# A change to a kernel

A Trainium2 kernel in Tile. Each change is traced through the code before it is run; then its result is given, and at the end why.

## The inputs

From the reference program:

~~~python
D_MODEL = 1024
BATCH = 1
SEQ = 512
DEPTH = 2
HEAD_DIM = 64
A_GROUPS = ((128, 1), (512, 4), (2048, 16))
A_HEADS_PER_GROUP = 4
A_HEADS = A_HEADS_PER_GROUP * len(A_GROUPS)
A_WIDTH = A_HEADS * HEAD_DIM
B_HEADS = D_MODEL // HEAD_DIM
B_WIDTH = B_HEADS * HEAD_DIM
N_A = DEPTH // 2
N_B = DEPTH - N_A
D_FF = 2816
CONV_W = 3
ROPE_DIM = HEAD_DIM // 4
ROPE_THETA = 500000.0
BLK = 128
EPS = 1e-6
NEG = -1e30
kernel_name = "yoco_dilated_fox_convffn_trunk"
_drawn_inputs = setup_inputs
def setup_inputs(seed: int = 0) -> dict:
    key = jax.random.key(seed)
    ks = jax.random.split(key, 14)
    def nrm(k, shape, fan_in):
        return jax.random.normal(k, shape, jnp.float32) * fan_in ** -0.5
    return {
        "x": jax.random.normal(ks[0], (BATCH, SEQ, D_MODEL), jnp.float32),
        "norm_gains": 1.0 + 0.05 * jax.random.normal(ks[1], (DEPTH, 4, D_MODEL), jnp.float32),
        "w_qkv_a": nrm(ks[2], (N_A, D_MODEL, 3 * A_WIDTH), D_MODEL),
        "w_o_a": nrm(ks[3], (N_A, A_WIDTH, D_MODEL), A_WIDTH),
        "w_q_b": nrm(ks[4], (N_B, D_MODEL, B_WIDTH), D_MODEL),
        "w_o_b": nrm(ks[5], (N_B, B_WIDTH, D_MODEL), B_WIDTH),
        "kv_norm": 1.0 + 0.05 * jax.random.normal(ks[6], (D_MODEL,), jnp.float32),
        "w_kvf": nrm(ks[7], (D_MODEL, 2 * B_WIDTH + B_HEADS), D_MODEL),
        "b_f": 3.0 + 0.5 * jax.random.normal(ks[8], (B_HEADS,), jnp.float32),
        "w_up": nrm(ks[9], (DEPTH, D_MODEL, 2 * D_FF), D_MODEL),
        "conv_w": nrm(ks[10], (DEPTH, CONV_W, 2 * D_FF), CONV_W),
        "conv_b": 0.01 * jax.random.normal(ks[11], (DEPTH, 2 * D_FF), jnp.float32),
        "w_down": nrm(ks[12], (DEPTH, D_FF, D_MODEL), D_FF),
    }
def setup_inputs(seed=0):
    import zlib
    import numpy as np
    out = dict(_drawn_inputs(seed))
    spreads = {}
    factors = {'conv_b': 4.734}
    for name, (base, spread) in spreads.items():
        noise = np.random.default_rng([zlib.crc32(name.encode()), seed]).standard_normal(out[name].shape)
        drawn = base * np.exp(spread * noise) if base else spread * noise
        out[name] = __import__('jax').numpy.asarray(drawn.astype(out[name].dtype))
    for name, factor in factors.items():
        out[name] = (out[name] * factor).astype(out[name].dtype)
    return out
~~~

## The kernel

This version passes the check below.

~~~python
from contextlib import ExitStack
import concourse.bass as bass
import concourse.tile as tile
from concourse import mybir
from concourse.masks import make_identity
from concourse._compat import with_exitstack
F32 = mybir.dt.float32
F32R = mybir.dt.float32r
BF16 = mybir.dt.bfloat16
AF = mybir.ActivationFunctionType
ALU = mybir.AluOpType
D = 1024
T = 512
NB = 4
KD = D // 128
HD = 64
DFF = 2816
NF = DFF // 128
EPS = 1e-6
NEG = -1e30
BIG = 3.0e38
class Weights:
    def __init__(self, nc, raw_pool, new_pair, pieces):
        self.nc, self.raw_pool, self.new_pair, self.pieces = nc, raw_pool, new_pair, pieces
        self.ahead, self.ahead_dma = 4, 2
        self.raw, self.ready = {}, {}
        self.n_dma = self.n_split = self.n_get = 0
    def load(self, n):
        while self.n_dma < min(n, len(self.pieces)):
            raw = self.raw_pool.tile([128, 1024], F32, tag="wraw", name="wraw")
            for dst, src in self.pieces[self.n_dma](raw):
                self.nc.sync.dma_start(dst, src)
            self.raw[self.n_dma] = raw
            self.n_dma += 1
    def split(self, n):
        while self.n_split < min(n, len(self.pieces)):
            self.load(self.n_split + 1 + self.ahead_dma)
            raw = self.raw.pop(self.n_split)
            pair = self.new_pair()
            self.nc.scalar.copy(pair[:, 0], raw)
            self.nc.vector.tensor_tensor(pair[:, 1], raw, pair[:, 0].bitcast(F32), ALU.subtract)
            self.ready[self.n_split] = (pair[:, 0], pair[:, 1])
            self.n_split += 1
    def get(self):
        self.n_get += 1
        self.split(self.n_get + self.ahead - 1)
        return self.ready.pop(self.n_get - 1)
@with_exitstack
def trunk_kernel(ctx, tc, x, norm_gains, w_qkv_a, w_o_a, w_q_b, w_o_b, kv_norm, w_kvf, b_f,
                 w_up, conv_w, conv_b, w_down, rope, out):
    nc = tc.nc
    act, dve, pool, pe, sp = nc.scalar, nc.vector, nc.gpsimd, nc.tensor, nc.sync
    cst = ctx.enter_context(tc.tile_pool(name="cst", bufs=1))
    p8 = ctx.enter_context(tc.tile_pool(name="p8", bufs=17))
    pw = ctx.enter_context(tc.tile_pool(name="pw", bufs=3))
    p4 = ctx.enter_context(tc.tile_pool(name="p4", bufs=6))
    p2 = ctx.enter_context(tc.tile_pool(name="p2", bufs=6))
    sml = ctx.enter_context(tc.tile_pool(name="sml", bufs=6))
    psp = ctx.enter_context(tc.tile_pool(name="psp", bufs=8, space=bass.MemoryType.PSUM))
    def t8(shape, dt=F32, name="t8"):
        return p8.tile(shape, dt, tag="t8", name=name)
    def t4(shape, dt=F32, name="t4"):
        return p4.tile(shape, dt, tag="t4", name=name)
    def t2(shape, dt=F32, name="t2"):
        return p2.tile(shape, dt, tag="t2", name=name)
    def bank(shape, name="bank"):
        return psp.tile(shape, F32, tag="ps", name=name)
    def small(n, name):
        return sml.tile([128, n], F32, tag=name, name=name)
    xv, outv = x[0], out[0]
    def cols(w, k0, nk, c0, nc_):
        return w[k0 * 128:(k0 + nk) * 128, c0:c0 + nc_].rearrange("(k p) c -> p k c", p=128)
    wqkv = w_qkv_a[0]
    pieces = []
    def add(f):
        pieces.append(f)
    for g in range(3):
        for s in range(4):
            def f(raw, g=g, s=s):
                v = raw.rearrange("p (k c) -> p k c", k=2)
                return [(v[:, :, 0:256], cols(wqkv, 2 * s, 2, g * 256, 256)),
                        (v[:, :, 256:512], cols(wqkv, 2 * s, 2, 768 + g * 256, 256))]
            add(f)
    for g in range(3):
        for s in range(2):
            add(lambda raw, g=g, s=s: [(raw.rearrange("p (k c) -> p k c", k=4),
                                        cols(wqkv, 4 * s, 4, 1536 + g * 256, 256))])
    def add_rows(w, n):
        for kc in range(n):
            add(lambda raw, kc=kc: [(raw, w[kc * 128:(kc + 1) * 128, :])])
    def add_cols(w, c):
        add(lambda raw, c=c: [(raw.rearrange("p (k c) -> p k c", k=8), cols(w, 0, 8, c, 128))])
    def add_ffn(l):
        for c in range(NF):
            add_cols(w_up[l], c * 128)
            add_cols(w_up[l], DFF + c * 128)
        add_rows(w_down[l], NF)
    add_rows(w_o_a[0], 6)
    add_ffn(0)
    for c in range(8):
        add_cols(w_kvf, c * 128)
    for hf in range(2):
        for s in range(4):
            add(lambda raw, hf=hf, s=s: [(raw.rearrange("p (k c) -> p k c", k=2),
                                          cols(w_kvf, 2 * s, 2, 1024 + hf * 512, 512))])
    for c in range(8):
        add_cols(w_q_b[0], c * 128)
    add_rows(w_o_b[0], 8)
    add_ffn(1)
    W = Weights(nc, pw, lambda: t8([128, 2, 1024], F32R, name="w"), pieces)
    ctx.enter_context(tc.manual_schedule())
    h = cst.tile([128, NB, D], F32, name="h")
    def load_x(b):
        sp.dma_start(h[:, b, :], xv[b * 128:(b + 1) * 128, :])
    def load_gain(src, name):
        t = t4([128, D], name=name)
        sp.dma_start(t, bass.AP(tensor=src.tensor, offset=src.offset, ap=[[0, 128], [1, D]]))
        return t
    load_x(0)
    W.load(1)
    gain_next = load_gain(norm_gains[0, 0], "gain00")
    W.load(2)
    load_x(1)
    W.load(3)
    rp = t4([128, 8, 32], name="rope")
    sp.dma_start(rp, rope)
    ident = cst.tile([128, 128], F32, name="ident")
    make_identity(nc, ident)
    eps_t = cst.tile([128, 1], F32, name="eps_t")
    dve.memset(eps_t, EPS)
    mask0 = cst.tile([128, 256], F32, name="mask0")
    mask2 = cst.tile([128, 128], F32, name="mask2")
    pool.memset(mask0, 0.0)
    pool.affine_select(mask0[:, 0:128], mask0[:, 0:128], pattern=[[1, 128]], compare_op=ALU.is_ge,
                       fill=NEG, base=0, channel_multiplier=-1)
    pool.affine_select(mask0[:, 128:256], mask0[:, 128:256], pattern=[[-1, 128]], compare_op=ALU.is_ge,
                       fill=NEG, base=0, channel_multiplier=1)
    same = cst.tile([128, 4], F32, name="same")
    dve.tensor_reduce(same, ident.rearrange("p (a c) -> p c a", c=4), axis=mybir.AxisListType.X, op=ALU.add)
    dve.tensor_scalar(same, same, -NEG, NEG, ALU.mult, ALU.add)
    dve.tensor_tensor(mask2.rearrange("p (a c) -> p a c", c=4),
                      mask0[:, 128:256].rearrange("p (a c) -> p a c", c=4),
                      same[:, None, :].to_broadcast([128, 32, 4]), ALU.add)
    sel = cst.tile([4, 4, HD], F32, name="sel")
    pool.memset(sel, 1.0)
    pool.affine_select(sel, sel, pattern=[[-1, 4], [0, HD]], compare_op=ALU.is_equal,
                       fill=0.0, base=0, channel_multiplier=1)
    def mm3(o, ah, al, bh, bl, first, last):
        pe.matmul(o, ah, bh, start=first, stop=False)
        pe.matmul(o, ah, bl, start=False, stop=False)
        pe.matmul(o, al, bh, start=False, stop=last)
    def rstd_of(src, eps_bias):
        sd = small(1, "sd")
        if eps_bias:
            act.activation(sd, src, AF.Sqrt, bias=eps_t)
        else:
            act.activation(sd, src, AF.Sqrt)
        r = small(1, "rs")
        dve.reciprocal(r, sd)
        return r
    def rstd_h(b):
        ss = small(1, "s1")
        junk = t2([128, D], BF16, name="junk")
        act.activation(junk, h[:, b, :], AF.Square, scale=1.0 / 32, accum_out=ss)
        return rstd_of(ss, True)
    H2 = (slice(0, 512), slice(512, 1024))
    def normed(b, r, gain):
        xn = t4([128, D], name="xn")
        for s in H2:
            dve.scalar_tensor_tensor(xn[:, s], h[:, b, s], r, gain[:, s], ALU.mult, ALU.mult)
        return xn
    class Mix:
        def __init__(self, gain):
            self.gain, self.st = gain, {}
        def half(self, b, hf, o):
            if hf == 0:
                self.st[b] = (small(2, "ss"), t4([128, D], name="mix"))
            ss, m = self.st[b]
            junk = t2([128, 512], BF16, name="junk")
            act.activation(junk, o, AF.Square, scale=1.0 / 32, accum_out=ss[:, hf:hf + 1])
            dve.tensor_tensor(m[:, H2[hf]], o, self.gain[:, H2[hf]], ALU.mult)
        def add(self, b):
            ss, m = self.st.pop(b)
            v = small(1, "vr")
            dve.tensor_scalar(v, ss[:, 0:1], ss[:, 1:2], EPS, ALU.add, ALU.add)
            r = rstd_of(v, False)
            dve.scalar_tensor_tensor(h[:, b, :], m, r, h[:, b, :], ALU.mult, ALU.add)
    def new_xT(name):
        hi = [t8([128, 4, T], F32R, name=f"{name}h{i}") for i in range(2)]
        lo = [t8([128, 4, T], F32R, name=f"{name}l{i}") for i in range(2)]
        return hi, lo
    def transpose_in(b, xn, xT):
        for i in range(2):
            pt = bank([128, 4, 128], name="xt_ps")
            for k in range(4):
                pe.transpose(pt[:, k, :], xn[:, (4 * i + k) * 128:(4 * i + k + 1) * 128], ident)
            s = slice(b * 128, b * 128 + 128)
            hi, lo = xT[0][i], xT[1][i]
            act.copy(hi[:, :, s], pt)
            dve.tensor_tensor(lo[:, :, s], pt, hi[:, :, s].bitcast(F32), ALU.subtract)
    def xs(xT, kc, s):
        return xT[0][kc // 4][:, kc % 4, s], xT[1][kc // 4][:, kc % 4, s]
    def feat_mm(w, xT, o, s):
        wh, wl = (t.rearrange("p (k c) -> p k c", k=8) for t in w)
        for kc in range(KD):
            bh, bl = xs(xT, kc, s)
            mm3(o[:, s], wh[:, kc, :], wl[:, kc, :], bh, bl, kc == 0, kc == KD - 1)
    ALL, LO, HI = slice(0, 512), slice(0, 256), slice(256, 512)
    def proj_out(KC, R, get_act, bd, ahead):
        banks = [[bank([128, 512], name="acc") for _ in range(2)] for _ in range(NB)]
        def step(kc, w, b, hf):
            ah, al = get_act(kc)
            s = slice(b * 128, b * 128 + 128)
            mm3(banks[b][hf], ah[:, s], al[:, s], w[0][:, H2[hf]], w[1][:, H2[hf]], kc == 0, kc == KC - 1)
        for kc in range(KC - R):
            w = W.get()
            for b in range(NB):
                for hf in range(2):
                    step(kc, w, b, hf)
        ws = []
        for b in range(NB):
            for hf in range(2):
                for i in range(R):
                    if b == 0 and hf == 0:
                        W.ahead = ahead + R - i
                        ws.append(W.get())
                    step(KC - R + i, ws[i], b, hf)
                bd.half(b, hf, banks[b][hf])
        W.ahead = 4
    class Boundary:
        def __init__(self, gain_mix, gain_next, name):
            self.mix, self.gain_next, self.name = Mix(gain_mix), gain_next, name
            self.xn, self.r = {}, {}
            self.xT = None
        def half(self, b, hf, o):
            self.mix.half(b, hf, o)
            if hf == 0:
                if b >= 2:
                    self.transpose(b - 2)
                if b >= 1:
                    self.norm(b - 1)
            else:
                self.mix.add(b)
        def norm(self, b):
            self.r[b] = rstd_h(b)
            self.xn[b] = normed(b, self.r[b], self.gain_next)
        def transpose(self, b):
            if self.xT is None:
                self.xT = new_xT(self.name)
            transpose_in(b, self.xn.pop(b), self.xT)
    class Final:
        def __init__(self, gain_mix):
            self.mix = Mix(gain_mix)
        def half(self, b, hf, o):
            self.mix.half(b, hf, o)
            if hf:
                self.mix.add(b)
                sp.dma_start(outv[b * 128:(b + 1) * 128, :], h[:, b, :])
    def first_products(bd, n):
        bd.norm(3)
        outs = [bank([128, T], name="first") for _ in range(n)]
        ws = []
        for i, o in enumerate(outs):
            ws.append(W.get())
            feat_mm(ws[i], bd.xT, o, LO)
            if i == 0:
                bd.transpose(2)
            if i == 2:
                bd.transpose(3)
        for w, o in zip(ws, outs):
            feat_mm(w, bd.xT, o, HI)
        return outs
    def load_conv(l):
        rows = t2([44, 4, 128], name="cv_rows")
        for j in range(3):
            sp.dma_start(rows[:, j, :], conv_w[l, j].rearrange("(c p) -> c p", p=128))
        sp.dma_start(rows[:, 3, :], conv_b[l].rearrange("(c p) -> c p", p=128))
        pc = bank([128, 4, 44], name="cv_ps")
        for j in range(4):
            pe.transpose(pc[:, j, :], rows[:, j, :], ident[:44, :44])
        cp = sml.tile([128, 4, 44], F32, tag="conv", name="conv", bufs=2)
        dve.tensor_copy(cp, pc)
        return cp
    def ffn(bd, cp, nxt, ahead):
        hT = [None] * 6
        hs = {}
        def prep(j):
            if j < NF // 2:
                hs[j] = t = t8([128, 2, 2, T], F32R, name="hs")
                src = hT[j // 2][:, 2 * (j % 2):2 * (j % 2) + 2, :]
                act.copy(t[:, 0], src)
                dve.tensor_tensor(t[:, 1], src, t[:, 0].bitcast(F32), ALU.subtract)
        def get_act(kc):
            if kc % 2 == 0 and kc // 2 + 1 not in hs:
                prep(kc // 2 + 1)
            return hs[kc // 2][:, 0, kc % 2], hs[kc // 2][:, 1, kc % 2]
        def post(c, banks):
            bb = t4([128, 2, T], name="bb")
            for s, ch in ((0, c), (1, NF + c)):
                ps = banks[s]
                act.activation(bb[:, s, :], ps, AF.Identity, bias=cp[:, 3, ch:ch + 1], scale=cp[:, 2, ch:ch + 1])
                dve.scalar_tensor_tensor(bb[:, s, 1:], ps[:, :T - 1], cp[:, 1, ch:ch + 1], bb[:, s, 1:],
                                         ALU.mult, ALU.add)
                dve.scalar_tensor_tensor(bb[:, s, 2:], ps[:, :T - 2], cp[:, 0, ch:ch + 1], bb[:, s, 2:],
                                         ALU.mult, ALU.add)
            act.activation(bb[:, 0, :], bb[:, 0, :], AF.Gelu_apprx_tanh)
            if c % 4 == 0:
                hT[c // 4] = t8([128, 4, T], name=f"hT{c // 4}")
            pool.tensor_tensor(hT[c // 4][:, c % 4, :], bb[:, 0, :], bb[:, 1, :], ALU.mult)
        first = first_products(bd, 4)
        post(0, first[0:2])
        post(1, first[2:4])
        for c in range(2, NF):
            if c == NF - 1:
                prep(0)
                prep(1)
            banks = []
            for s in range(2):
                o = bank([128, T], name="up")
                feat_mm(W.get(), bd.xT, o, ALL)
                banks.append(o)
            post(c, banks)
        proj_out(NF, 4, get_act, nxt, ahead)
    st = t4([128, 12, 36], name="stat")
    pool.memset(st, 0.0)
    xT = new_xT("xa")
    xn = {}
    def tok(t, g, b):
        if g == 0:
            return t[:, b * 128:(b + 1) * 128]
        return t.rearrange("p (l r) -> p r l", r=4)[:, b, :]
    def ax(g, b, kc):
        return tok(xT[0][kc // 4][:, kc % 4, :], g, b), tok(xT[1][kc // 4][:, kc % 4, :], g, b)
    qks, qkT, PT, V = {}, {}, {}, {}
    def qk_post(g, b, o):
        qk = t2([128, 8, HD], name="qk")
        act.copy(qk.rearrange("p a d -> p (a d)"), o)
        tu = t2([128, 2, 8, 16], name="tu")
        rb = 4 * min(g, 1) + b
        c2 = rp[:, rb, None, 0:16].to_broadcast([128, 8, 16])
        s_lo = rp[:, rb, None, 16:24].to_broadcast([128, 8, 8])
        s_hi = rp[:, rb, None, 24:32].to_broadcast([128, 8, 8])
        pool.tensor_tensor(tu[:, 0], qk[:, :, 0:16], c2, ALU.mult)
        pool.tensor_tensor(tu[:, 1, :, 0:8], qk[:, :, 8:16], s_lo, ALU.mult)
        pool.tensor_tensor(tu[:, 1, :, 8:16], qk[:, :, 0:8], s_hi, ALU.mult)
        pool.tensor_tensor(qk[:, :, 0:16], tu[:, 0], tu[:, 1], ALU.add)
        qks[g, b] = qk
    def qk_transpose(g, b):
        qk = qks.pop((g, b)).rearrange("p a d -> p (a d)")
        o = bank([128, 4, 128], name="qkT_ps")
        for i in range(4):
            pe.transpose(o[:, i, :], qk[:, i * 128:(i + 1) * 128], ident)
        if b == 0:
            qkT[g] = t8([128, 4, 4, 128], name=f"qkT{g}")
        dve.tensor_copy(qkT[g][:, b], o)
    P = {}
    def softmax(g, b, hd, s, mask, p):
        gb = 4 * g + b
        dve.tensor_tensor_reduce(p, s, mask, -0.125, BIG, ALU.add, ALU.min, st[:, gb, hd:hd + 1])
        act.activation(p, p, AF.Exp, bias=st[:, gb, hd:hd + 1], scale=-1.0,
                       accum_out=st[:, gb, 32 + hd:33 + hd])
    def scores(g, b):
        q = qkT[g]
        k0 = 0 if (g == 0 and b) else 1
        n = 256 if g == 0 else 128
        p = None
        for hh in range(2):
            hs_ = slice(64 * hh, 64 * hh + 64)
            o = bank([128, 2, n], name="s_ps")
            for pr in range(2):
                if g == 0:
                    ov = o[:, pr, k0 * 128:].rearrange("p (k c) -> p k c", c=128)
                    pe.matmul(ov, q[hs_, b, pr, :], q[hs_, b - 1 + k0:b + 1, 2 + pr, :], start=True, stop=True)
                else:
                    pe.matmul(o[:, pr, :], q[hs_, b, pr, :], q[hs_, b, 2 + pr, :], start=True, stop=True)
            if g == 0 or hh == 0:
                p = t2([128, 512 // n, n], name="p")
                P[g, b, hh] = p
            for pr in range(2):
                if g == 0:
                    softmax(g, b, 2 * pr + hh, o[:, pr, k0 * 128:], mask0[:, k0 * 128:], p[:, pr, k0 * 128:])
                else:
                    softmax(g, b, 2 * pr + hh, o[:, pr, :], mask0[:, 128:256] if g == 1 else mask2,
                            p[:, 2 * hh + pr, :])
    def p_transpose(g, b):
        if b == 0:
            PT[g] = [t8([128, 4, 4, 128], name=f"PT{g}_{i}") for i in range(2 if g == 0 else 1)]
        for pr in range(len(PT[g])):
            p = P.pop((g, b, pr))
            o = bank([128, 4, 128], name="pT_ps")
            js = [0, 1, 2, 3] if (g or b) else [1, 3]
            pf = p.rearrange("p a c -> p (a c)")
            for j in js:
                pe.transpose(o[:, j, :], pf[:, j * 128:(j + 1) * 128], ident)
            if len(js) == 4:
                act.copy(PT[g][pr][:, b], o)
            else:
                for j in js:
                    act.copy(PT[g][pr][:, b, j], o[:, j, :])
    oraw = {}
    def pv(g, pr):
        o = bank([128, T], name="o_ps")
        for b in range(4):
            for hh in range(2):
                hd = 2 * pr + hh
                ov = o[64 * hh:64 * hh + 64, b * 128:(b + 1) * 128]
                vs = slice(hd * 64, hd * 64 + 64)
                if g == 0:
                    ks = [0, 1] if b else [1]
                    for k in ks:
                        pe.matmul(ov, V[g][:, b - 1 + k, vs], PT[g][hh][:, b, 2 * pr + k, :],
                                  start=k == ks[0], stop=k == 1)
                else:
                    pe.matmul(ov, V[g][:, b, vs], PT[g][0][:, b, 2 * hh + pr, :], start=True, stop=True)
        t = t2([128, T], name="oraw")
        nat = (lambda a: a) if g == 0 else (lambda a: a.rearrange("p (l r) -> p r l", r=4))
        src = o if g == 0 else o.rearrange("p (r l) -> p r l", r=4)
        act.copy(nat(t), src)
        oraw[g, pr] = t
    fac = {}
    def stat_transpose(g):
        o = bank([36, 4, 128], name="st_ps")
        for b in range(4):
            pe.transpose(o[:, b, :], st[:, 4 * g + b, :], ident)
        if g == 0:
            fac["m"] = t8([4, 3, T], name="st_m")
            fac["l"] = t8([4, 3, T], name="st_l")
        for key, p0 in (("m", 0), ("l", 32)):
            d, s = fac[key][:, g, :], o[p0:p0 + 4].rearrange("p b c -> p (b c)")
            if g:
                d = d.rearrange("p (l r) -> p r l", r=4)
                s = s.rearrange("p (r l) -> p r l", r=4)
            act.copy(d, s)
    def factors():
        m, l = fac["m"], fac["l"]
        mn = t2([4, T], name="mn")
        dve.tensor_tensor(mn, m[:, 0, :], m[:, 1, :], ALU.min)
        dve.tensor_tensor(mn, mn, m[:, 2, :], ALU.min)
        dve.tensor_tensor(m, mn[:, None, :].to_broadcast([4, 3, T]), m, ALU.subtract)
        act.activation(m, m, AF.Exp)
        dve.tensor_tensor(l, l, m, ALU.mult)
        dve.tensor_tensor(mn, l[:, 0, :], l[:, 1, :], ALU.add)
        dve.tensor_tensor(mn, mn, l[:, 2, :], ALU.add)
        dve.reciprocal(mn, mn)
        dve.tensor_tensor(m, m, mn[:, None, :].to_broadcast([4, 3, T]), ALU.mult)
    OT = {}
    def combine(g, pr):
        fb = bank([128, T], name="f_ps")
        pe.matmul(fb, sel[:, 2 * pr:2 * pr + 2, :], fac["m"][:, g, :], start=True, stop=True)
        o = oraw.pop((g, pr))
        dve.tensor_tensor(o, o, fb, ALU.mult)
        if pr == 0:
            OT[g] = t8([128, 2, 2, T], F32R, name=f"OT{g}")
        act.copy(OT[g][:, 0, pr, :], o)
        dve.tensor_tensor(OT[g][:, 1, pr, :], o, OT[g][:, 0, pr, :].bitcast(F32), ALU.subtract)
    def v_proj(g, between):
        banks = []
        ws = [[t.rearrange("p (k c) -> p k c", k=4) for t in W.get()] for _ in range(2)]
        for b in range(4):
            if b % 2 == 0:
                banks.append(bank([128, 2, 256], name="v_ps"))
            for kc in range(KD):
                wh, wl = ws[kc // 4]
                ah, al = ax(g, b, kc)
                mm3(banks[b // 2][:, b % 2, :], ah, al, wh[:, kc % 4, :], wl[:, kc % 4, :],
                    kc == 0, kc == KD - 1)
            if b % 2:
                for f in between[b // 2]:
                    f()
        V[g] = t4([128, 4, 256], name=f"V{g}")
        for i in range(2):
            act.copy(V[g][:, 2 * i:2 * i + 2, :], banks[i])
    def later(f, *a):
        return lambda: f(*a)
    L = later
    xn[0] = normed(0, rstd_h(0), gain_next)
    transpose_in(0, xn[0], xT)
    W.split(2)
    xn[1] = normed(1, rstd_h(1), gain_next)
    load_x(2)
    W.split(3)
    load_x(3)
    W.split(4)
    ws = []
    for b in range(NB):
        o = bank([128, T], name="qk_ps")
        for kc in range(KD):
            if kc == 5 and b + 1 < NB:
                transpose_in(b + 1, xn[b + 1], xT)
                if b + 2 < NB:
                    xn[b + 2] = normed(b + 2, rstd_h(b + 2), gain_next)
            if b == 0 and kc % 2 == 0:
                ws.append([t.rearrange("p (k c) -> p k c", k=2) for t in W.get()])
            wh, wl = ws[kc // 2]
            ah, al = ax(0, b, kc)
            mm3(o, ah, al, wh[:, kc % 2, :], wl[:, kc % 2, :], kc == 0, kc == KD - 1)
        qk_post(0, b, o)
    def qk_proj(g, between):
        banks = [bank([128, T], name="qk_ps") for _ in range(4)]
        for s in range(4):
            w = W.get()
            wh, wl = (t.rearrange("p (k c) -> p k c", k=2) for t in w)
            for b in range(4):
                for k in range(2):
                    kc = 2 * s + k
                    ah, al = ax(g, b, kc)
                    mm3(banks[b], ah, al, wh[:, k, :], wl[:, k, :], kc == 0, kc == KD - 1)
            for f in between[s]:
                f()
        for b in range(4):
            qk_post(g, b, banks[b])
    qk_proj(1, [[L(qk_transpose, 0, 0), L(qk_transpose, 0, 1)],
                [L(qk_transpose, 0, 2), L(scores, 0, 0)],
                [L(qk_transpose, 0, 3), L(scores, 0, 1)],
                [L(scores, 0, 2), L(p_transpose, 0, 0)]])
    qk_proj(2, [[L(qk_transpose, 1, 0), L(qk_transpose, 1, 1), L(scores, 0, 3), L(p_transpose, 0, 1)],
                [L(qk_transpose, 1, 2), L(scores, 1, 0), L(p_transpose, 0, 2)],
                [L(qk_transpose, 1, 3), L(scores, 1, 1), L(p_transpose, 0, 3)],
                [L(scores, 1, 2), L(p_transpose, 1, 0)]])
    v_proj(0, [[L(qk_transpose, 2, 0), L(qk_transpose, 2, 1), L(scores, 1, 3), L(p_transpose, 1, 1)],
               [L(qk_transpose, 2, 2), L(qk_transpose, 2, 3), L(scores, 2, 0), L(scores, 2, 1),
                L(p_transpose, 1, 2), L(p_transpose, 1, 3)]])
    v_proj(1, [[L(scores, 2, 2), L(scores, 2, 3), L(pv, 0, 0), L(p_transpose, 2, 0)],
               [L(pv, 0, 1), L(p_transpose, 2, 1), L(p_transpose, 2, 2), L(p_transpose, 2, 3),
                L(stat_transpose, 0), L(stat_transpose, 1), L(stat_transpose, 2), factors]])
    v_proj(2, [[L(pv, 1, 0), L(pv, 1, 1)],
               [L(combine, 0, 0), L(combine, 0, 1), L(combine, 1, 0), L(combine, 1, 1)]])
    for pr in range(2):
        pv(2, pr)
    for pr in range(2):
        combine(2, pr)
    cp = load_conv(0)
    bd = Boundary(load_gain(norm_gains[0, 1], "gain01"), load_gain(norm_gains[0, 2], "gain02"), "xb")
    proj_out(6, 4, lambda kc: (OT[kc // 2][:, 0, kc % 2, :], OT[kc // 2][:, 1, kc % 2, :]), bd, 4)
    bd2 = Boundary(load_gain(norm_gains[0, 3], "gain03"), load_gain(kv_norm, "gainkv"), "xk")
    ffn(bd, cp, bd2, 4)
    gq = load_gain(norm_gains[1, 0], "gain10")
    kT = [t8([128, 4, T], name=f"kT{i}") for i in range(2)]
    first = first_products(bd2, 4)
    for c in range(8):
        if c < 4:
            o = first[c]
        else:
            o = bank([128, T], name="k_ps")
            feat_mm(W.get(), bd2.xT, o, ALL)
        (act.copy if c % 2 else dve.tensor_copy)(kT[c // 4][:, c % 4, :], o)
    wf = t2([128, 3, 8, 16], name="wf")
    sp.dma_start(wf[:, 0], w_kvf[:, 2048:2064].rearrange("(k p) c -> p k c", p=128))
    wfh = sml.tile([128, 8, 16], F32R, tag="wfh", name="wfh", bufs=1)
    wfl = sml.tile([128, 8, 16], F32R, tag="wfl", name="wfl", bufs=1)
    dve.tensor_copy(wfh, wf[:, 0])
    dve.tensor_tensor(wfl, wf[:, 0], wfh.bitcast(F32), ALU.subtract)
    bfc = sml.tile([16, 1], F32, tag="bfc", name="bfc", bufs=1)
    sp.dma_start(bfc, b_f.rearrange("(p o) -> p o", o=1))
    fo = bank([16, T], name="f_ps")
    for kc in range(KD):
        bh, bl = xs(bd2.xT, kc, ALL)
        mm3(fo, wfh[:, kc, :], wfl[:, kc, :], bh, bl, kc == 0, kc == KD - 1)
    z = t2([16, T], name="z")
    act.activation(z, fo, AF.Identity, bias=bfc)
    u = t2([16, T], name="u")
    e = t2([16, T], name="e")
    dve.tensor_scalar(u, z, -1.0, None, ALU.mult)
    dve.tensor_tensor(u, u, z, ALU.min)
    act.activation(e, u, AF.Exp)
    dve.tensor_scalar(u, e, 1.0, None, ALU.add)
    dve.scalar_tensor_tensor(e, u, -1.0, e, ALU.add, ALU.subtract)
    dve.tensor_scalar(z, z, 0.0, None, ALU.min)
    lg = t2([16, T], name="lg")
    act.activation(lg, u, AF.Ln)
    dve.reciprocal(u, u)
    dve.tensor_tensor(e, e, u, ALU.mult)
    dve.tensor_tensor(lg, lg, e, ALU.subtract)
    dve.tensor_tensor(z, z, lg, ALU.subtract)
    dve.memset(u, 1.0)
    c8 = t2([16, T], name="c8")
    dve.tensor_tensor_scan(c8, u, z, 0.0, ALU.mult, ALU.add)
    dve.tensor_scalar(c8, c8, 8.0, None, ALU.mult)
    cd = tc.dram_tile([16, T], F32, name="cd")
    sp.dma_start(cd, c8)
    Vt = [t8([128, 4, 512], name=f"Vt{i}") for i in range(2)]
    for hf in range(2):
        banks = [bank([128, 512], name="v_ps") for _ in range(4)]
        for s in range(4):
            w = W.get()
            wh, wl = (t.rearrange("p (k c) -> p k c", k=2) for t in w)
            for b in range(4):
                for k in range(2):
                    kc = 2 * s + k
                    ah, al = xs(bd2.xT, kc, slice(b * 128, b * 128 + 128))
                    mm3(banks[b], ah, al, wh[:, k, :], wl[:, k, :], kc == 0, kc == KD - 1)
            if hf == 1:
                transpose_in(s, xnq.pop(s), xTq)
                if s + 1 < NB:
                    xnq[s + 1] = normed(s + 1, bd2.r[s + 1], gq)
        for b in range(4):
            (act.copy if b % 2 else dve.tensor_copy)(Vt[hf][:, b, :], banks[b])
        if hf == 0:
            cqp = bank([128, 4, 16], name="cq_ps")
            for b in range(4):
                pe.transpose(cqp[:, b, :], c8[:, b * 128:(b + 1) * 128], ident[:16, :16])
            cq = sml.tile([128, 4, 16], F32, tag="cq", name="cq", bufs=1)
            dve.tensor_copy(cq, cqp)
            xTq = new_xT("xq")
            xnq = {0: normed(0, bd2.r[0], gq)}
    cks = {}
    def load_ck(j):
        t = t4([128, 2, T], name="ck")
        s = cd[2 * j:2 * j + 2, :]
        sp.dma_start(t, bass.AP(tensor=s.tensor, offset=s.offset, ap=[[0, 128], [T, 2], [1, T]]))
        cks[j] = t
    qT = {}
    qps = {}
    def q_part(j, i):
        if i == 0:
            qps[j] = (bank([128, T], name="q_ps"), [t.rearrange("p (k c) -> p k c", k=8) for t in W.get()])
        o, (wh, wl) = qps[j]
        for kc in (2 * i, 2 * i + 1):
            bh, bl = xs(xTq, kc, ALL)
            mm3(o, wh[:, kc, :], wl[:, kc, :], bh, bl, kc == 0, kc == KD - 1)
        if i == 3:
            qT[j] = t2([128, T], name="qT")
            act.copy(qT[j], o)
            del qps[j]
    prob = {}
    bia = {}
    def f_bias(j, i):
        n = (i + 1) * 128
        bias = t4([128, 2, T], name="bias")
        for hh in range(2):
            hd = 2 * j + hh
            pool.tensor_scalar(bias[:, hh, :n], cks[j][:, hh, :n], -1.0, cq[:, i, hd:hd + 1], ALU.mult, ALU.add)
        pool.affine_select(bias[:, :, n - 128:n], bias[:, :, n - 128:n], pattern=[[0, 2], [-1, 128]],
                           compare_op=ALU.is_ge, fill=NEG, base=0, channel_multiplier=1)
        bia[j, i] = bias
    def f_scores(j, i):
        n = (i + 1) * 128
        s = [bank([128, T], name="s_ps") for _ in range(2)]
        for hh in range(2):
            hs_ = slice(64 * hh, 64 * hh + 64)
            pe.matmul(s[hh][:, :n], qT[j][hs_, i * 128:(i + 1) * 128], kT[j // 4][hs_, j % 4, :n],
                      start=True, stop=True)
        return s
    def f_exp(j, i, s):
        n = (i + 1) * 128
        bias = bia.pop((j, i))
        p = t4([128, 2, T], name="prob")
        nm, ls = small(2, "nm"), small(2, "ls")
        for hh in range(2):
            dve.tensor_tensor_reduce(p[:, hh, :n], s[hh][:, :n], bias[:, hh, :n], -0.125, BIG, ALU.add, ALU.min,
                                     nm[:, hh:hh + 1])
            act.activation(p[:, hh, :n], p[:, hh, :n], AF.Exp, bias=nm[:, hh:hh + 1], scale=-1.0,
                           accum_out=ls[:, hh:hh + 1])
        prob[j, i] = (p, ls)
    def f_norm(j, i):
        n = (i + 1) * 128
        p, ls = prob[j, i]
        rl = small(2, "rl")
        dve.reciprocal(rl, ls)
        for hh in range(2):
            dve.tensor_scalar(p[:, hh, :n], p[:, hh, :n], rl[:, hh:hh + 1], None, ALU.mult)
    pT = {}
    def f_transpose(j, i):
        p, _ = prob.pop((j, i))
        for hh in range(2):
            o = bank([128, 4, 128], name="pT_ps")
            for k in range(i + 1):
                pe.transpose(o[:, k, :], p[:, hh, k * 128:(k + 1) * 128], ident)
            t = t2([128, 4, 128], name="pT")
            (act.copy if hh else dve.tensor_copy)(t[:, :i + 1], o[:, :i + 1])
            pT[j, i, hh] = t
    ops = {}
    OTb = {}
    def f_pv(j, i):
        if i == 0:
            ops[j] = bank([128, T], name="o_ps")
        o = ops[j]
        for k in range(i + 1):
            for hh in range(2):
                hd = 2 * j + hh
                pe.matmul(o[64 * hh:64 * hh + 64, i * 128:(i + 1) * 128],
                          Vt[hd // 8][:, k, (hd % 8) * 64:(hd % 8) * 64 + 64], pT[j, i, hh][:, k, :],
                          start=k == 0, stop=k == i)
        del pT[j, i, 0], pT[j, i, 1]
        if i == 3:
            if j % 2 == 0:
                OTb[j // 2] = t8([128, 2, 2, T], F32R, name=f"OTb{j // 2}")
            t = OTb[j // 2]
            act.copy(t[:, 0, j % 2, :], o)
            dve.tensor_tensor(t[:, 1, j % 2, :], o, t[:, 0, j % 2, :].bitcast(F32), ALU.subtract)
            del ops[j]
    units = [(j, i) for j in range(8) for i in range(4)]
    load_ck(0)
    for i in range(4):
        q_part(0, i)
    f_bias(0, 0)
    for n in range(len(units) + 2):
        if n < len(units):
            j, i = units[n]
            if i == 0 and j + 1 < 8:
                load_ck(j + 1)
            s = f_scores(j, i)
        if n >= 2:
            f_pv(*units[n - 2])
        if 1 <= n <= len(units):
            f_norm(*units[n - 1])
        if n < len(units):
            f_exp(j, i, s)
            if n + 1 < len(units):
                f_bias(*units[n + 1])
            if j + 1 < 8:
                q_part(j + 1, i)
        if 1 <= n <= len(units):
            f_transpose(*units[n - 1])
    cp = load_conv(1)
    bd = Boundary(load_gain(norm_gains[1, 1], "gain11"), load_gain(norm_gains[1, 2], "gain12"), "xc")
    proj_out(8, 4, lambda kc: (OTb[kc // 2][:, 0, kc % 2, :], OTb[kc // 2][:, 1, kc % 2, :]), bd, 4)
    ffn(bd, cp, Final(load_gain(norm_gains[1, 3], "gain13")), 0)
_INS = ["x", "norm_gains", "w_qkv_a", "w_o_a", "w_q_b", "w_o_b", "kv_norm", "w_kvf", "b_f",
        "w_up", "conv_w", "conv_b", "w_down"]
_OUTS = [((1, 512, 1024), "float32")]
def _rope_table():
    import numpy as np
    inv = np.float32(500000.0) ** (-np.arange(0, 16, 2, dtype=np.float32) / np.float32(16))
    ang = np.arange(T, dtype=np.float32)[:, None] * inv.astype(np.float32)[None, :]
    c, s = np.cos(ang), np.sin(ang)
    t = np.concatenate([c, c, -s, s], axis=1).astype(np.float32)
    n = np.arange(T)
    g1 = n.reshape(128, 4).T.reshape(-1)
    return np.ascontiguousarray(t[np.concatenate([n, g1])].reshape(8, 128, 32).transpose(1, 0, 2))
def kernel(**inputs):
    import numpy as _np
    import concourse.bacc as _bacc
    import concourse.tile as _tile
    from concourse import mybir as _mybir
    from concourse.bass_utils import run_bass_kernel_spmd as _run
    nc = _bacc.Bacc("TRN2", target_bir_lowering=False, num_devices=1)
    arrays, args = {}, []
    vals = [(name, _np.ascontiguousarray(inputs[name])) for name in _INS] + [("rope", _rope_table())]
    for name, a in vals:
        arrays[f"in_{name}_dram"] = a
        args.append(nc.dram_tensor(f"in_{name}_dram", a.shape, _mybir.dt.from_np(a.dtype), kind="ExternalInput").ap())
    for i, (shape, dtype) in enumerate(_OUTS):
        dt = _mybir.dt.from_np(_np.dtype(dtype))
        args.append(nc.dram_tensor(f"out_{i}_dram", shape, dt, kind="ExternalOutput").ap())
    with _tile.TileContext(nc) as tc:
        trunk_kernel(tc, *args)
    r = _run(nc, [arrays], core_ids=[0])
    return r.results[0]["out_0_dram"]
~~~

## The check

Each version is built for the chip and then run in the instruction-level simulator with its race detector on. The run must end, and the outputs must be finite and agree with the reference within bounds. A version can fail by a data race, a semaphore race, a deadlock, NaN or inf, wrong values, a read of memory that it has not written, or a refusal by the build. The simulator fills memory that was never written with NaN and refuses most reads of bytes that still belong to an earlier tile. Tile gives a tile its slot at its first write; tiles of one tag take their slots in the order in which the code first writes them, while other ready work may be reordered; a deadlock over slots is found when the kernel is built. The race detector takes semaphore waits and drains, with what follows from them, as order. Queue order serves between TensorE's matmuls and transposes, except in the row-tile case below; on another engine it does not order a compute instruction's write after an earlier compute instruction's read, whatever the distance. It also counts as data races, when nothing orders them, two engines on one PSUM bank and 32-partition quadrant, reads included; two matmuls from different row tiles of one tiling mode into one bank and quadrant; and two Pool instructions in which different Q7 cores both read or both write the same 16 partitions, the cores being counted from each operand's start partition. A wait on an engine's compute instruction covers its earlier compute instructions. Most reads of SBUF or PSUM bytes last written under another tensor's name are refused, padding included.

## Change 1, to the kernel above

~~~diff
--- before.py
+++ after.py
@@ -20,14 +20,14 @@
 NEG = -1e30
 BIG = 3.0e38
 class Weights:
-    def __init__(self, nc, raw_pool, new_pair, pieces):
-        self.nc, self.raw_pool, self.new_pair, self.pieces = nc, raw_pool, new_pair, pieces
+    def __init__(self, nc, new_raw, new_pair, pieces):
+        self.nc, self.new_raw, self.new_pair, self.pieces = nc, new_raw, new_pair, pieces
         self.ahead, self.ahead_dma = 4, 2
         self.raw, self.ready = {}, {}
         self.n_dma = self.n_split = self.n_get = 0
     def load(self, n):
         while self.n_dma < min(n, len(self.pieces)):
-            raw = self.raw_pool.tile([128, 1024], F32, tag="wraw", name="wraw")
+            raw = self.new_raw(self.n_dma)
             for dst, src in self.pieces[self.n_dma](raw):
                 self.nc.sync.dma_start(dst, src)
             self.raw[self.n_dma] = raw
@@ -107,7 +107,14 @@
         add_cols(w_q_b[0], c * 128)
     add_rows(w_o_b[0], 8)
     add_ffn(1)
-    W = Weights(nc, pw, lambda: t8([128, 2, 1024], F32R, name="w"), pieces)
+    early = []
+    def new_raw(n):
+        if n >= 6:
+            return pw.tile([128, 1024], F32, tag="wraw", name="wraw")
+        if n % 2 == 0:
+            early.append(t8([128, 2, 1024], name="wearly"))
+        return early[-1][:, n % 2]
+    W = Weights(nc, new_raw, lambda: t8([128, 2, 1024], F32R, name="w"), pieces)
     ctx.enter_context(tc.manual_schedule())
     h = cst.tile([128, NB, D], F32, name="h")
     def load_x(b):
@@ -116,18 +123,23 @@
         t = t4([128, D], name=name)
         sp.dma_start(t, bass.AP(tensor=src.tensor, offset=src.offset, ap=[[0, 128], [1, D]]))
         return t
+    eps_t = cst.tile([128, 1], F32, name="eps_t")
+    dve.memset(eps_t, EPS)
     load_x(0)
+    gain_next = load_gain(norm_gains[0, 0], "gain00")
     W.load(1)
-    gain_next = load_gain(norm_gains[0, 0], "gain00")
-    W.load(2)
     load_x(1)
-    W.load(3)
+    W.load(4)
+    load_x(2)
     rp = t4([128, 8, 32], name="rope")
     sp.dma_start(rp, rope)
+    load_x(3)
+    act.activation(sml.tile([128, 1], F32, tag="sd", name="warm"), eps_t, AF.Sqrt)
     ident = cst.tile([128, 128], F32, name="ident")
     make_identity(nc, ident)
-    eps_t = cst.tile([128, 1], F32, name="eps_t")
-    dve.memset(eps_t, EPS)
+    warm = bank([128, 512], name="warm")
+    for i in range(24):
+        pe.transpose(warm[:, 0:128], ident, ident)
     mask0 = cst.tile([128, 256], F32, name="mask0")
     mask2 = cst.tile([128, 128], F32, name="mask2")
     pool.memset(mask0, 0.0)
@@ -206,7 +218,7 @@
             bh, bl = xs(xT, kc, s)
             mm3(o[:, s], wh[:, kc, :], wl[:, kc, :], bh, bl, kc == 0, kc == KD - 1)
     ALL, LO, HI = slice(0, 512), slice(0, 256), slice(256, 512)
-    def proj_out(KC, R, get_act, bd, ahead):
+    def proj_out(KC, R, get_act, bd, ahead, hook=None):
         banks = [[bank([128, 512], name="acc") for _ in range(2)] for _ in range(NB)]
         def step(kc, w, b, hf):
             ah, al = get_act(kc)
@@ -217,6 +229,8 @@
             for b in range(NB):
                 for hf in range(2):
                     step(kc, w, b, hf)
+            if hook:
+                hook(kc)
         ws = []
         for b in range(NB):
             for hf in range(2):
@@ -333,7 +347,9 @@
         return tok(xT[0][kc // 4][:, kc % 4, :], g, b), tok(xT[1][kc // 4][:, kc % 4, :], g, b)
     qks, qkT, PT, V = {}, {}, {}, {}
     def qk_post(g, b, o):
-        qk = t2([128, 8, HD], name="qk")
+        if b == 0:
+            qks[g] = t8([128, 4, 8, HD], name=f"qk{g}")
+        qk = qks[g][:, b]
         act.copy(qk.rearrange("p a d -> p (a d)"), o)
         tu = t2([128, 2, 8, 16], name="tu")
         rb = 4 * min(g, 1) + b
@@ -344,9 +360,8 @@
         pool.tensor_tensor(tu[:, 1, :, 0:8], qk[:, :, 8:16], s_lo, ALU.mult)
         pool.tensor_tensor(tu[:, 1, :, 8:16], qk[:, :, 0:8], s_hi, ALU.mult)
         pool.tensor_tensor(qk[:, :, 0:16], tu[:, 0], tu[:, 1], ALU.add)
-        qks[g, b] = qk
     def qk_transpose(g, b):
-        qk = qks.pop((g, b)).rearrange("p a d -> p (a d)")
+        qk = qks[g][:, b].rearrange("p a d -> p (a d)")
         o = bank([128, 4, 128], name="qkT_ps")
         for i in range(4):
             pe.transpose(o[:, i, :], qk[:, i * 128:(i + 1) * 128], ident)
@@ -473,14 +488,12 @@
     def later(f, *a):
         return lambda: f(*a)
     L = later
+    W.ahead = 1
     xn[0] = normed(0, rstd_h(0), gain_next)
+    W.split(1)
     transpose_in(0, xn[0], xT)
+    xn[1] = normed(1, rstd_h(1), gain_next)
     W.split(2)
-    xn[1] = normed(1, rstd_h(1), gain_next)
-    load_x(2)
-    W.split(3)
-    load_x(3)
-    W.split(4)
     ws = []
     for b in range(NB):
         o = bank([128, T], name="qk_ps")
@@ -491,6 +504,7 @@
                     xn[b + 2] = normed(b + 2, rstd_h(b + 2), gain_next)
             if b == 0 and kc % 2 == 0:
                 ws.append([t.rearrange("p (k c) -> p k c", k=2) for t in W.get()])
+                W.ahead = 4 if kc == 6 else 2
             wh, wl = ws[kc // 2]
             ah, al = ax(0, b, kc)
             mm3(o, ah, al, wh[:, kc % 2, :], wl[:, kc % 2, :], kc == 0, kc == KD - 1)
@@ -505,10 +519,10 @@
                     kc = 2 * s + k
                     ah, al = ax(g, b, kc)
                     mm3(banks[b], ah, al, wh[:, k, :], wl[:, k, :], kc == 0, kc == KD - 1)
+                if s == 3:
+                    qk_post(g, b, banks[b])
             for f in between[s]:
                 f()
-        for b in range(4):
-            qk_post(g, b, banks[b])
     qk_proj(1, [[L(qk_transpose, 0, 0), L(qk_transpose, 0, 1)],
                 [L(qk_transpose, 0, 2), L(scores, 0, 0)],
                 [L(qk_transpose, 0, 3), L(scores, 0, 1)],
@@ -517,21 +531,24 @@
                 [L(qk_transpose, 1, 2), L(scores, 1, 0), L(p_transpose, 0, 2)],
                 [L(qk_transpose, 1, 3), L(scores, 1, 1), L(p_transpose, 0, 3)],
                 [L(scores, 1, 2), L(p_transpose, 1, 0)]])
-    v_proj(0, [[L(qk_transpose, 2, 0), L(qk_transpose, 2, 1), L(scores, 1, 3), L(p_transpose, 1, 1)],
+    v_proj(0, [[L(scores, 1, 3), L(qk_transpose, 2, 0), L(qk_transpose, 2, 1), L(p_transpose, 1, 1)],
                [L(qk_transpose, 2, 2), L(qk_transpose, 2, 3), L(scores, 2, 0), L(scores, 2, 1),
                 L(p_transpose, 1, 2), L(p_transpose, 1, 3)]])
     v_proj(1, [[L(scores, 2, 2), L(scores, 2, 3), L(pv, 0, 0), L(p_transpose, 2, 0)],
-               [L(pv, 0, 1), L(p_transpose, 2, 1), L(p_transpose, 2, 2), L(p_transpose, 2, 3),
-                L(stat_transpose, 0), L(stat_transpose, 1), L(stat_transpose, 2), factors]])
-    v_proj(2, [[L(pv, 1, 0), L(pv, 1, 1)],
-               [L(combine, 0, 0), L(combine, 0, 1), L(combine, 1, 0), L(combine, 1, 1)]])
-    for pr in range(2):
-        pv(2, pr)
-    for pr in range(2):
-        combine(2, pr)
+               [L(stat_transpose, 0), L(stat_transpose, 1), L(stat_transpose, 2), factors,
+                L(p_transpose, 2, 1), L(p_transpose, 2, 2), L(p_transpose, 2, 3), L(pv, 0, 1)]])
+    v_proj(2, [[L(pv, 1, 0), L(pv, 1, 1)], [L(combine, 0, 0), L(combine, 0, 1)]])
+    pv(2, 0)
+    combine(1, 0)
+    pv(2, 1)
+    combine(1, 1)
+    def late(kc):
+        if kc == 0:
+            combine(2, 0)
+            combine(2, 1)
     cp = load_conv(0)
     bd = Boundary(load_gain(norm_gains[0, 1], "gain01"), load_gain(norm_gains[0, 2], "gain02"), "xb")
-    proj_out(6, 4, lambda kc: (OT[kc // 2][:, 0, kc % 2, :], OT[kc // 2][:, 1, kc % 2, :]), bd, 4)
+    proj_out(6, 4, lambda kc: (OT[kc // 2][:, 0, kc % 2, :], OT[kc // 2][:, 1, kc % 2, :]), bd, 4, late)
     bd2 = Boundary(load_gain(norm_gains[0, 3], "gain03"), load_gain(kv_norm, "gainkv"), "xk")
     ffn(bd, cp, bd2, 4)
     gq = load_gain(norm_gains[1, 0], "gain10")
~~~

### Trace

1. Inventory, in diff order.
- `Weights` takes `new_raw(n)`. Pieces 0 to 5 land in halves of three `t8` tiles "wearly", later pieces in tag "wraw".
- Prologue: `eps_t` set earlier, loads of `h`, gain and rope reordered, one `Sqrt` into tag "sd", and 24 transposes into a bank "warm".
- `proj_out` gains `hook`, called after each `kc` of its first loop.
- `qk` moves from `t2` to one `t8` tile per group.
- Startup uses `W.ahead` 1, 2, then 4.
- `qk_proj` posts each bank inside `s == 3`.
- The `v_proj` lists are reordered. `combine(2, 0)` and `combine(2, 1)` move into `late`, run as the hook of the first `proj_out`.

2. Early raw tiles. Are they written before they are read, and legal? `early[-1][:, n % 2]` is [128, 1024], the shape `raw` had, and `split` calls `self.load(self.n_split + 1 + self.ahead_dma)` before popping. `W.load(4)` fills early tiles 0 and 1. The `get` at kc=2 reaches `split(3)`, hence `load(5)`, which creates early tile 2; kc=4 reaches `load(6)`, its second half. Piece 6 goes to "wraw". Each half is DMA-written in full before `act.copy(pair[:, 0], raw)`. Closed.

3. Startup order. `W.split(1)` makes pair 0 and `W.split(2)` pair 1. Gets at kc=0, 2, 4, 6 ask for split 1, 3, 4, 5, so pieces 0 to 3 are ready in order. With `ahead` 4, the first get of `qk_proj(1)` is n_get=5 and asks for split 8. `load_x(2)` and `load_x(3)` come before `normed(2)` and `normed(3)`. Nothing is missing.

4. Warm-up. The `Sqrt` reads `eps_t`, set by the memset now placed above it. `ident` is complete before the transposes by tracked dependence. "warm" is written by TensorE only, on one row tile, in one bank, and never read; after the 24th transpose its slot can go. The output is F32, matching `ident`, and the operand shapes are 128×128. Harmless.

5. `t8` slots, 17. Could the qk tiles overfill them? Startup: xT 4, early 1 by then, pairs up to 5, qk0 1, so 11. Inside `v_proj(0)`: xT 4, qk2 1, qkT1 or qkT2 1, PT0 2 and PT1 1, two held pairs plus three ready 5: 14. Inside `v_proj(1)` at its fullest: xT 4, PT0 2, PT1 1, PT2 1, qkT2 at most 1, pairs 5, `st_m` and `st_l` 2: 16. Fits. In `v_proj(2)`: xT 4, PT1, PT2, fac 2, pairs 5, OT0: 14.

6. `t2` slots, 6. In `v_proj(1)`, P(2,0) to P(2,3) with oraw(0,0) make 5; `p_transpose(2, 0)` frees one before `mn` takes one in `factors`. So 5 again, and `mn` is gone before oraw(0,1). Later at most four oraw tiles live together. `stat_transpose` stands after the last `scores(2, 3)`, so `st` is complete. Holds.

7. `qk_post` inside s=3. Each call follows the b-th bank's last `mm3` (kc=7), so the sum is finished. `qk_transpose(g, b)` reads `qks[g][:, b]` after Pool's rotation into the same tile, and dependences are tracked. No failure.

8. The hook. `proj_out(6, 4, ..., bd, 4, late)` has KC=6, R=4, so the first loop runs kc = 0 and 1. Trip kc=0 runs `step(0, w, b, hf)` for all four b and both hf, each with `start` true on `banks[b][hf]`. Each is `bank([128, 512])`, a whole 2 KiB bank of tag "ps". That first-writes eight acc tiles. The pool is `tc.tile_pool(name="psp", bufs=8, ...)`, so all eight slots are taken once every earlier bank has gone.
Then `hook(0)` runs `combine(2, 0)`, which does `fb = bank([128, T], name="f_ps")` and `pe.matmul(fb, sel[...], fac["m"][:, 2, :], ...)`. This is a ninth tile of the same tag. Is any acc tile released before it is needed?

9. Following that. An acc tile is read only in `bd.half(b, hf, banks[b][hf])`, in the second loop, after `step` for kc = 2, 3, 4 and 5. The first of these reads bank (0,0), after `mm3` with `get_act(4)` and `get_act(5)`. Those read `OT[4 // 2] = OT[2]`, written only by `combine(2, 0)` (which creates it at `pr == 0`) and `combine(2, 1)`. So `f_ps` needs an acc slot; the acc slot needs `bd.half`; `bd.half` needs the kc=4 and 5 products; these need `OT[2]`; `OT[2]` needs `f_ps`. A closed cycle.

10. Could order rescue it? Tiles of one tag get slots in the code's writing order, and the eight acc tiles are first written at kc=0, before `f_ps`. So `f_ps` cannot go ahead of them. No other tile shares the blame: "cv_ps" of `load_conv` is read by `dve.tensor_copy` and released earlier. The Trainium skill's PSUM page gives 8 banks of 2 KiB per partition, so a ninth whole bank does not exist. The second and third hook calls do not matter: kc=1 does nothing, and `ffn` passes no hook.

11. Other places. `combine(0, *)` in `v_proj(2)` and `combine(1, *)` after `pv(2, 0)` and `pv(2, 1)` run before `proj_out` and free their banks. `OT[0]` and `OT[1]` are complete before kc = 0 to 3. New operands sit in memory their engines reach: Pool still touches only SBUF, `qk` and `tu` among it.

12. Weighing. Steps 2 to 7 turn up nothing on the way. Step 9 gives a cycle that holds on every schedule and concerns slots, so the build should find it before any simulated access. The forecast is a deadlock over PSUM slots at the first `combine(2, 0)` in `late`.

Verdict before the run: it deadlocks (chance of passing: 3 in 100).

### Result

The version deadlocked.

~~~text
DeadlockException: Deadlock detected!
Tile wraw_1618 (needed by I-1619, InstDMACopy from kernel.py::32) is waiting for a slot of tag 'wraw' (without tag= or offset=, a tile's tag is its name) of pool 'pw' (bufs=3); all of that tag's slots are held by wraw_1353, wraw_1549, wraw_1589.
Tile f_ps_1578 (needed by I-1579, InstMatmult from kernel.py::464) is waiting for a slot of tag 'ps' of pool 'psp' (bufs=8); all of that tag's slots are held by acc_1541, acc_1542, acc_1543, acc_1544, acc_1545, acc_1546, acc_1547, acc_1548.
If the tiles on a line above must be live at the same time, raise bufs= for their tag or give some of them another tag.
  line 763, in kernel: with _tile.TileContext(nc) as tc:
~~~

## Trying a fix

Steps 8 and 9 found it: `f_ps_1578` is `fb` of `combine(2, 0)`, and acc_1541 to acc_1548 fill the 8 slots of 'ps'. `wraw_1618` is secondary: `wraw_1353` likely awaits its ScalarE split copy behind `combine`. The hook must run before all eight are written.

~~~diff
--- before.py
+++ after.py
@@ -230,6 +230,6 @@
                 for hf in range(2):
                     step(kc, w, b, hf)
-            if hook:
-                hook(kc)
+                if hook:
+                    hook(kc, b)
         ws = []
         for b in range(NB):
@@ -543,6 +543,6 @@
     pv(2, 1)
     combine(1, 1)
-    def late(kc):
-        if kc == 0:
+    def late(kc, b):
+        if kc == 0 and b == 2:
             combine(2, 0)
             combine(2, 1)
~~~

After b = 2 of kc = 0 six acc tiles are written, leaving two slots for the two `fb` tiles. VectorE reads release these before bank (3, 0) needs one, and `OT[2]` is complete before kc = 4. Tag t8 holds about 10 of 17: two `fac` tiles, three OT and five pairs. Tag t2 holds two `oraw` tiles and the conv rows at most. The remaining risk is a race or slot fault that the build stop hid. Chance of passing: 90 in 100.

The patched version passed the check.

The run confirms that six accumulators written before the hook leave room for both `fb` tiles; it was not run on a chip. The patch breaks the slot cycle itself and keeps both calls deferred into the first trip of `proj_out`, now ahead of its b = 3 products. By the code, `b == 0` or `b == 1` would leave room too. The forecast's t8 count is too high. The pairs are four when the hook runs, and of the two `fac` tiles only `st_m` is still needed, since `st_l` has its last reader in `factors`. With three OT tiles the sum is 8.

## Why change 1 failed

The deciding rule is that a slot is given at first write, as the check's statement says, and held until the tile's last access; the code shows the accesses, and the message confirms the holders. Before the change, both group 2 calls of `combine` stood ahead of `proj_out`, so their banks were taken before any accumulator was written, and neither their release nor `OT[2]` needed an accumulator.

On a chip. The build stops while the instructions are being ordered, so no program exists and nothing reaches a chip.

The trace in hindsight. The forecast was right by the true cause: steps 8 and 9 decided it. In step 10, "The second and third hook calls do not matter" miscounts. With KC=6 and R=4 the first loop has two trips, so the failing version has two hook calls and no third. The message also lists a wait on `wraw`, which the trace did not foresee. The counts of step 6 hold on a recount. In step 5 the totals for `v_proj(1)` and `v_proj(2)` are too high. In `v_proj(1)`, `qkT2` has its last reader in `scores(2, 3)`, and the two held pairs have theirs in the b = 3 products, before `st_m` and `st_l` are written, so the code needs 13 tiles at most and not 16. In `v_proj(2)`, `st_l` has had its last reader in `factors`, and `PT1`, xT and the two held pairs have had theirs before `OT0` is written, so at most 12 tiles are live there, ahead of `OT0`, and not 14. The conclusion that 17 slots suffice is untouched. The patched version's pass bears out that the place of the hook was the fault, and that steps 2 to 7 had missed nothing that the check refuses.

To carry over. When a step that needs a PSUM bank moves into an accumulation loop, count the banks of its tag already first-written at that point, and check whether their release needs the moved step's result.
